# A change to a kernel

A Trainium2 kernel in Tile. Each change is traced through the code before it is run; then its result is given, and at the end why.

## The reference

~~~python
import math
import jax, jax.numpy as jnp
from jax import lax
import numpy as np
D_MODEL = 1024
BATCH = 1
SEQ = 2048
DEPTH = 1
GRID_W = 64
MIX_WIDTH = 2 * D_MODEL
HG_WIDTH = MIX_WIDTH // 2
HG_HEAD_DIM = 128
HG_HEADS = HG_WIDTH // HG_HEAD_DIM
HG_CHUNK = 32
NA_WIDTH = MIX_WIDTH - HG_WIDTH
NA_HEAD_DIM = 64
NA_HEADS = NA_WIDTH // NA_HEAD_DIM
NA_ROWS_MAX = 8
NA_KC = 16
NA_SPAN = 2 * NA_KC
IN_COLS = 5 * HG_WIDTH + 4 * NA_WIDTH
ADA_COLS = 3 * D_MODEL
DEEPNORM_ALPHA = (2 * DEPTH) ** 0.25
DEEPNORM_BETA = (8 * DEPTH) ** -0.25
LN_EPS = 1e-5
RMS_EPS = 1e-6
kernel_name = "hymba_hgrn2_natten_deepnorm_encoder"
def _layernorm(x):
    xf = x.astype(jnp.float32)
    mu = jnp.mean(xf, axis=-1, keepdims=True)
    var = jnp.mean(jnp.square(xf - mu), axis=-1, keepdims=True)
    return (xf - mu) * lax.rsqrt(var + LN_EPS)
def _rmsnorm(x, g):
    xf = x.astype(jnp.float32)
    return xf * lax.rsqrt(jnp.mean(jnp.square(xf), axis=-1, keepdims=True) + RMS_EPS) * g.astype(jnp.float32)
def _hgrn2_lower_bounds(lb_logits):
    p = jax.nn.softmax(lb_logits.astype(jnp.float32), axis=0)
    cs = jnp.cumsum(p, axis=0)
    return cs - cs[0:1]
def _hgrn2_chunk_scan(q, k, v, log_f):
    B, H, S, DK = q.shape
    DV = v.shape[-1]
    C = HG_CHUNK
    N = S // C
    q, k, log_f = (t.reshape(B, H, N, C, DK) for t in (q, k, log_f))
    v = v.reshape(B, H, N, C, DV)
    b = jnp.cumsum(log_f, axis=3)
    b_mid = b[:, :, :, C // 2 - 1:C // 2]
    b_last = b[:, :, :, C - 1:]
    scores = jnp.einsum('bhntd,bhnsd->bhnts', q * jnp.exp(b - b_mid), k * jnp.exp(b_mid - b))
    lower_tri = jnp.tril(jnp.ones((C, C), dtype=bool))
    scores = jnp.where(lower_tri, scores, 0.0)
    o_intra = jnp.einsum('bhnts,bhnsv->bhntv', scores, v)
    q_inter = q * jnp.exp(b)
    k_end = k * jnp.exp(b_last - b)
    decay = jnp.exp(b_last[:, :, :, 0])
    def step(state, xs):
        qc, kc, vc, dc = xs
        o = jnp.einsum('bhtd,bhdv->bhtv', qc, state)
        state = dc[..., None] * state + jnp.einsum('bhtd,bhtv->bhdv', kc, vc)
        return state, o
    xs = tuple(jnp.moveaxis(t, 2, 0) for t in (q_inter, k_end, v, decay))
    _, o_inter = lax.scan(step, jnp.zeros((B, H, DK, DV), q.dtype), xs)
    o = o_intra + jnp.moveaxis(o_inter, 0, 2)
    return o.reshape(B, H, S, DV)
def _hgrn2_branch(q_in, i_in, zf_fw, zf_bw, g_in, lb_fw, lb_bw, norm_g):
    B, S, _ = q_in.shape
    def heads(t):
        return t.astype(jnp.float32).reshape(B, S, HG_HEADS, HG_HEAD_DIM).transpose(0, 2, 1, 3)
    q = heads(q_in)
    v = heads(i_in)
    def direction(z, lb, flip):
        f = heads(lb + (1.0 - lb) * jax.nn.sigmoid(z.astype(jnp.float32)))
        qq, vv = q, v
        if flip:
            f, qq, vv = (jnp.flip(t, axis=2) for t in (f, q, v))
        o = _hgrn2_chunk_scan(qq, 1.0 - f, vv, jnp.log(f))
        return jnp.flip(o, axis=2) if flip else o
    o = direction(zf_fw, lb_fw, False) + direction(zf_bw, lb_bw, True)
    o = _rmsnorm(o.transpose(0, 2, 1, 3), norm_g).reshape(B, S, HG_WIDTH)
    return o.astype(g_in.dtype) * jax.nn.silu(g_in)
def _neighbourhood_attention(q, k, v, rpb):
    B, H, R, W, dh = q.shape
    KR = min(NA_ROWS_MAX, R)
    nqb = W // NA_KC
    qc = jnp.arange(W)
    cs = jnp.clip(qc - NA_KC // 2, 0, W - NA_KC)
    ks = jnp.minimum(cs[::NA_KC], W - NA_SPAN)
    key_cols = ks[:, None] + jnp.arange(NA_SPAN)
    qcols = qc.reshape(nqb, NA_KC)
    cs_b = cs.reshape(nqb, NA_KC)
    kc3 = key_cols[:, None, :]
    col_mask = (kc3 >= cs_b[:, :, None]) & (kc3 < cs_b[:, :, None] + NA_KC)
    col_off = jnp.clip(kc3 - qcols[:, :, None] + NA_KC - 1, 0, 2 * NA_KC - 2)
    col_bias = rpb.astype(jnp.float32)[:, :, col_off]
    scale = NA_HEAD_DIM ** -0.5
    def one_row(r):
        rs = jnp.clip(r - KR // 2, 0, R - KR)
        k_rows = lax.dynamic_slice_in_dim(k, rs, KR, axis=2)
        v_rows = lax.dynamic_slice_in_dim(v, rs, KR, axis=2)
        k_blk = jnp.take(k_rows, key_cols, axis=3)
        v_blk = jnp.take(v_rows, key_cols, axis=3)
        q_row = lax.dynamic_index_in_dim(q, r, axis=2, keepdims=False).reshape(B, H, nqb, NA_KC, dh)
        s = jnp.einsum('bhjqd,bhrjcd->bhjqrc', q_row, k_blk).astype(jnp.float32) * scale
        row_off = rs + jnp.arange(KR) - r + NA_ROWS_MAX - 1
        bias = jnp.take(col_bias, row_off, axis=1).transpose(0, 2, 3, 1, 4)
        s = jnp.where(col_mask[:, :, None, :], s + bias[None], -jnp.inf)
        p = jax.nn.softmax(s.reshape(B, H, nqb, NA_KC, KR * NA_SPAN), axis=-1)
        p = p.reshape(B, H, nqb, NA_KC, KR, NA_SPAN).astype(v.dtype)
        o = jnp.einsum('bhjqrc,bhrjcd->bhjqd', p, v_blk)
        return o.reshape(B, H, W, dh)
    return lax.map(one_row, jnp.arange(R))
def setup_inputs(seed: int = 0) -> dict:
    key = jax.random.key(seed)
    ks = jax.random.split(key, 12)
    f32 = jnp.float32
    x = jax.random.normal(ks[0], (BATCH, SEQ, D_MODEL), f32)
    c = jax.random.normal(ks[1], (BATCH, D_MODEL), f32)
    ada_w = jax.random.normal(ks[2], (DEPTH, D_MODEL, ADA_COLS), f32) * D_MODEL ** -0.5
    ada_b = jax.random.normal(ks[3], (DEPTH, ADA_COLS), f32) * 0.02
    w_in = jax.random.normal(ks[4], (DEPTH, D_MODEL, IN_COLS), f32) * D_MODEL ** -0.5
    lb_logits = jax.random.normal(ks[5], (2, DEPTH, HG_WIDTH), f32)
    hg_norm_g = 1.0 + 0.02 * jax.random.normal(ks[6], (DEPTH, HG_HEAD_DIM), f32)
    rpb = jax.random.normal(ks[7], (DEPTH, NA_HEADS, 2 * NA_ROWS_MAX - 1, 2 * NA_KC - 1), f32) * 0.1
    w_out = jax.random.normal(ks[8], (DEPTH, MIX_WIDTH, D_MODEL), f32) * (MIX_WIDTH ** -0.5 * DEEPNORM_BETA)
    ln_g = 1.0 + 0.02 * jax.random.normal(ks[9], (DEPTH, D_MODEL), f32)
    ln_b = 0.02 * jax.random.normal(ks[10], (DEPTH, D_MODEL), f32)
    return {"x": x, "c": c, "ada_w": ada_w, "ada_b": ada_b, "w_in": w_in, "lb_logits": lb_logits,
            "hg_norm_g": hg_norm_g, "rpb": rpb, "w_out": w_out, "ln_g": ln_g, "ln_b": ln_b}
def reference(x, c, ada_w, ada_b, w_in, lb_logits, hg_norm_g, rpb, w_out, ln_g, ln_b):
    B, S, D = x.shape
    R = S // GRID_W
    lb_fw_all = _hgrn2_lower_bounds(lb_logits[0])
    lb_bw_all = _hgrn2_lower_bounds(lb_logits[1])
    c_act = jax.nn.silu(c)
    split_pts = np.cumsum([HG_WIDTH] * 5 + [NA_WIDTH] * 3).tolist()
    def na_heads(t):
        return t.reshape(B, R, GRID_W, NA_HEADS, NA_HEAD_DIM).transpose(0, 3, 1, 2, 4)
    for l in range(DEPTH):
        mod = c_act @ ada_w[l] + ada_b[l]
        shift, scale, gate = jnp.split(mod, 3, axis=-1)
        h = (_layernorm(x) * (1.0 + scale[:, None, :]) + shift[:, None, :]).astype(x.dtype)
        proj = h @ w_in[l]
        q_h, i_h, zf_fw, zf_bw, g_h, q_n, k_n, v_n, g_n = jnp.split(proj, split_pts, axis=-1)
        y_hg = _hgrn2_branch(q_h, i_h, zf_fw, zf_bw, g_h, lb_fw_all[l], lb_bw_all[l], hg_norm_g[l])
        o_na = _neighbourhood_attention(na_heads(q_n), na_heads(k_n), na_heads(v_n), rpb[l])
        o_na = o_na.transpose(1, 0, 3, 2, 4).reshape(B, S, NA_WIDTH)
        y_na = o_na * jax.nn.silu(g_n)
        y = jnp.concatenate([y_hg, y_na], axis=-1) @ w_out[l]
        z = DEEPNORM_ALPHA * x + gate[:, None, :] * y
        x = (_layernorm(z) * ln_g[l] + ln_b[l]).astype(x.dtype)
    return x
_drawn_inputs = setup_inputs
def setup_inputs(seed=0):
    import zlib
    import numpy as np
    out = dict(_drawn_inputs(seed))
    spreads = {}
    factors = {'ada_b': 4.584, 'hg_norm_g': 68.912, 'rpb': 62.222, 'ln_g': 22.032, 'ln_b': 23.242}
    for name, (base, spread) in spreads.items():
        noise = np.random.default_rng([zlib.crc32(name.encode()), seed]).standard_normal(out[name].shape)
        drawn = base * np.exp(spread * noise) if base else spread * noise
        out[name] = __import__('jax').numpy.asarray(drawn.astype(out[name].dtype))
    for name, factor in factors.items():
        out[name] = (out[name] * factor).astype(out[name].dtype)
    return out
~~~

## The kernel

This version passes the check below. Parts that the changes do not touch are left out, as marked.

~~~python
import math
from contextlib import ExitStack, contextmanager
from itertools import chain
import concourse.bass as bass
import concourse.tile as tile
from concourse import mybir
from concourse.masks import make_identity
from concourse._compat import with_exitstack
F32 = mybir.dt.float32
F32R = mybir.dt.float32r
U32 = mybir.dt.uint32
AF = mybir.ActivationFunctionType
ALU = mybir.AluOpType
PSUM = bass.MemoryType.PSUM
D = 1024
SEQ = 2048
P = 128
KT = D // P
HALF = 1024
GRP = 512
NHEAD = 8
NPAIR = 8
GW = 64
# ... lines 24 to 27 left out
PRI = 1500
RMS_EPS = 1e-6
KS = (0, 8, 24, 32)
WR = 4
AHEAD = 10
@with_exitstack
def body(ctx: ExitStack, tc: tile.TileContext, t):
    nc = tc.nc
    dve, act, pool, pe = nc.vector, nc.scalar, nc.gpsimd, nc.tensor
    dma = nc.sync.dma_start
# ... lines 38 to 41 left out
    hp = main.enter_context(tc.tile_pool(name="hp", bufs=1))
    wp = main.enter_context(tc.tile_pool(name="wp", bufs=2))
# ... lines 44 to 46 left out
    def psum_phase(name, psb, pmap={}):
        with tc.tile_pool(name="p" + name, bufs=1, space=PSUM, reuse_waits="tile") as q:
# ... lines 49 to 51 left out
    def phase(name, bufs, smap={}):
        with tc.tile_pool(name=name, bufs=1, reuse_waits="tile") as p:
            cur.update(pool=p, bufs=bufs, smap=smap)
            yield
    def dram(name, shape, dt=F32):
        if name in t:
            return t[name]
        return nc.dram_tensor(name, shape, dt, kind="Internal").ap()
    yq = [dram(f"yq{i}", (16, P, 512)) for i in range(4)]
    part_d = dram("part_d", (12, P, 512))
    gate_d = dram("gate_d", (8, P))
    c_d = dram("c_d", (D,))
    hs = [dram(f"hs{k}", (P, 2, HALF)) for k in range(KT)]
# ... lines 65 to 72 stand in the diff
    tedge = dram("tedge", (NPAIR, 3, 16, 15, 2, 32))
    tint = dram("tint", (NPAIR, 3, 16, 22, 2, 32))
    cnt = [0]
    def nm(s):
        cnt[0] += 1
        return f"{s}_{cnt[0]}"
    def tl(tag, dt=F32, shape=None):
        if tag in cur["smap"]:
            tag = cur["smap"][tag]
            return sh.tile([P, 512], dt, tag=tag, name=nm(tag), bufs=SH[tag])
        return cur["pool"].tile([P, 512] if shape is None else shape, dt, tag=tag, name=nm(tag), bufs=cur["bufs"].get(tag, 1))
    def y_store(i, tok, yv, dma=dma):
# ... lines 85 to 88 left out
    def ps(tag="mx"):
        if tag == "pj":
            return pp.tile([P, 512], F32, tag=tag, name=nm("pj"))
        tag = cur["map"].get(tag, tag)
        return cur["psum"].tile([P, 512], F32, tag=tag, name=nm("ps"), bufs=cur["ps"][tag])
# ... lines 94 to 107 left out
    mod = {}
# ... lines 109 to 114 left out
        act.activation(r, c8, AF.Exp, scale=-1.0)
# ... lines 116 to 133 left out
    def gate_load(m):
        if m == 0:
            mod["h"] = [short(), short()]
            for i in range(2):
                dma(mod["h"][i], c_d[i * 512:(i + 1) * 512].rearrange("(o n) -> o n", o=1).to_broadcast([P, 512]))
        mod[m] = [tl("x"), tl("x")]
        for i in range(2):
            dma(mod[m][i], t["ada_g"][m][:, i * 512:(i + 1) * 512])
    def gate_sum(m):
        at = adab[:, 16 + m:17 + m]
        for i, dst in enumerate((gsum[:, m:m + 1], gatec[:, m:m + 1])):
            w = mod[m][i]
            pinned(dve.tensor_tensor_reduce(w, w, mod["h"][i], scale=1.0, scalar=at, op0=ALU.mult, op1=ALU.add, accum_out=dst))
            at = dst
        if m == KT - 1:
            dma(gate_d.rearrange("m p -> p m"), gatec)
# ... lines 150 to 155 left out
        act.activation(dst, l, AF.Exp, scale=-0.5)
# ... lines 157 to 161 left out
        xs = []
# ... lines 163 to 169 left out
    def x_stat(mv, xs, i, pin=lambda x: x):
        st = cp.tile([P, 2, 6], F32, tag="bnst", name=nm("bnst"), bufs=4)
        for a in range(2):
            pin(dve.bn_stats(st[:, a, :], xs[i][a]))
        dve.bn_aggr(mv[:, i, :], st)
    def x_rates(mv):
        r = cp.tile([P, 4], F32, tag="xr", name=nm("xr"), bufs=2)
        rstd_of(r, mv[:, :, 1])
        b = cp.tile([P, 4], F32, tag="xb", name=nm("xb"), bufs=2)
        dve.scalar_tensor_tensor(b, mv[:, :, 0], -1.0, r, op0=ALU.mult, op1=ALU.mult)
        return mv, r, b
    def x_mv():
        return cp.tile([P, 4, 2], F32, tag="xmv", name=nm("xmv"), bufs=2)
    def x_stats(xs, pin=lambda x: x):
        mv = x_mv()
        for i in range(4):
            x_stat(mv, xs, i, pin)
        return x_rates(mv)
    def x_scale(xs, how, a, on_act=2, rows=range(4), pin=lambda x: x):
# ... lines 189 to 199 left out
    def h_high(pt, k, hi, early=False):
        tmp = short()
        act.activation(tmp, pt, AF.Identity, scale=scale1[:, k:k + 1], bias=shift[:, k:k + 1])
# ... lines 203 to 209 left out
        dve.tensor_tensor(lo, tmp, hi, op=ALU.subtract)
    hts = {}
# ... lines 212 to 217 left out
        his, los = [], []
        with tc.high_priority(offset=pri):
            for i in range(nb):
                raw = raws() if raws else wp.tile([P, 512], F32, tag="wraw", name=nm("wr"), bufs=WR)
# ... lines 222 to 225 left out
                    hi = wp.tile([P, 512], F32R, tag="whi", name=nm("wh"), bufs=4)
                    lo = wp.tile([P, 512], F32R, tag="wlo", name=nm("wl"), bufs=4)
# ... lines 228 to 232 left out
    def proj_mm(pz, his, los, g, k):
        wh = his[k // 4][:, (k % 4) * P:(k % 4 + 1) * P]
        wl = los[k // 4][:, (k % 4) * P:(k % 4 + 1) * P]
        for n, (a, b) in enumerate(((wh, hts[g, k, 0]), (wh, hts[g, k, 1]), (wl, hts[g, k, 0]))):
            pe.matmul(pz, a, b, start=(k == 0 and n == 0), stop=(k == KT - 1 and n == 2))
    def vproj(src, dst, half, feed=None, fine=False):
        his, los = feed.take(4) if feed else load_split(lambda i: src[:, i * 512:(i + 1) * 512], 4)
        for t2 in range(2):
            pzs = [ps("pj"), ps("pj")]
# ... lines 242 to 269 left out
        pinned(dve.tensor_tensor(lbt, lg, lg, op=ALU.subtract))
# ... lines 271 to 291 left out
        act.activation(e, e, AF.Exp, scale=-1.0)
    def rms_out(u, g, o_sb, sg, tok, rest=False):
# ... lines 294 to 306 left out
        act.activation(r, pss, AF.Ln, scale=1.0 / 128.0, bias=eps_rms)
        act.activation(r, r, AF.Exp, scale=-0.5)
        dve.tensor_mul(r, r, o_sb)
        yv = tl("t")
        dve.tensor_tensor(yv, r, sg, op=ALU.mult)
# ... lines 312 to 314 left out
    HCOL = (("f", 2048), ("b", 3072), ("q", 0), ("i", 1024), ("g", 4096))
    KUS = 0.68
    def hgrn_dense(u, half, bygroup=False, reload=None, feed=None):
        st = {"e": {}, "q": {}, "v": {}, "sg": {}}
# ... lines 319 to 344 left out
        for gs in ((0,), (1,)) if bygroup else ((0, 1),):
# ... lines 346 to 349 left out
                    pz = ps("pj")
# ... lines 351 to 362 left out
    HTOT = 2 * len(HCOL) * KT * KUS
# ... lines 364 to 415 left out
            pu = ps("pu")
# ... lines 417 to 495 left out
            po = ps("po")
# ... lines 497 to 551 left out
        for _ in tail:
# ... lines 553 to 555 left out
    def hgrn_tail(u, half, sgs, ubs, decs, qibs, os_, decb_all):
        R = None
# ... lines 558 to 563 left out
        for g in (1, 0):
            po = os_[g]
            pend = []
            for b in range(3, -1, -1):
# ... lines 568 to 577 left out
                R = rn
# ... lines 579 to 624 left out
        for hh in range(2):
# ... lines 626 to 643 left out
    def bias_pair(p):
        src = nb_d[p * 15:(p + 1) * 15].rearrange("r (q m) -> r q m", m=64)
        pinned(dma(tint[p].rearrange("j q r h k -> r (j q) (h k)")[7:15], src[3:11]))
        pinned(dma(tedge[p].rearrange("j q r h k -> r (j q) (h k)"), src))
    JT = (0, 1, 1, 2)
    def table_ap(tab, nrow, jt, nq, row0, n):
        base = tab[jt, 0, row0, 0, 0:1]
        return bass.AP(tab.tensor, base.offset, [[64, nq], [nrow * 64, 16], [1, n * 64]])
    def load_bias(p, j, kind, pin=lambda x: x):
        bt = tl("bias", shape=[P, cur["bias"], 2, 32])
        bf = bt.rearrange("p a h k -> p (a h k)")
        jt = JT[j]
        if kind == "mid":
            pin(nc.gpsimd.dma_start(bf, table_ap(tint[p], 22, jt, 8, 0, 15)))
        elif kind == "top":
            dma(bf[0:64, 0:11 * 64], table_ap(tint[p], 22, jt, 4, 4, 11))
            dma(bf[64:128, 0:8 * 64], table_ap(tedge[p], 15, jt, 4, 4, 8))
            pool.memset(bf[64:128, 8 * 64:11 * 64], BIG)
        else:
            pool.memset(bf[0:64, 0:4 * 64], BIG)
            nc.gpsimd.dma_start(bf[0:64, 4 * 64:12 * 64], table_ap(tedge[p], 15, jt, 4, 0, 8))
            nc.gpsimd.dma_start(bf[64:128, 0:12 * 64], table_ap(tint[p], 22, jt, 4, 4, 12))
        return bt
# ... lines 667 to 683 left out
        with tc.high_priority(offset=PRI):
# ... lines 685 to 687 left out
    NCOL = (("q", 5120), ("k", 6144), ("g", 8192))
    NCOL0 = (("k", 6144), ("q", 5120), ("g", 8192))
    def evac(pt):
        raw = tl("raw")
        with tc.high_priority(offset=PRI):
            act.activation(raw, pt, AF.Copy)
        return raw
    class Feed:
        def __init__(self, cts):
            self.cts, self.raws, self.tiles = cts, [], []
        def load(self, n):
            while len(self.raws) < min(n, len(self.cts)):
                wv = t["w_in"][self.cts[len(self.raws)]]
                with tc.high_priority(offset=PRI):
                    self.raws.append([])
                    for i in range(2):
                        raw = wp.tile([P, 512], F32, tag="wraw", name=nm("wr"), bufs=WR)
                        dma(raw, wv[:, i * 512:(i + 1) * 512])
                        self.raws[-1].append(raw)
        def split(self, n):
            self.load(n)
            while len(self.tiles) < min(n, len(self.cts)):
                self.tiles.append(([], []))
                for raw in self.raws[len(self.tiles) - 1]:
                    hi = wp.tile([P, 512], F32R, tag="whi", name=nm("wh"), bufs=4)
                    lo = wp.tile([P, 512], F32R, tag="wlo", name=nm("wl"), bufs=4)
                    tc.keep_in_program_order(act.activation(hi, raw, AF.Copy))
                    dve.tensor_tensor(lo, raw, hi, op=ALU.subtract)
                    for x, y in zip(self.tiles[-1], (hi, lo)):
                        x.append(y)
    class Chunks:
        def __init__(self, srcs):
            self.srcs, self.raws, self.tiles, self.taken, self.due = srcs, [], [], 0, []
        def load(self, n):
            while len(self.raws) < min(n, len(self.srcs)):
                with tc.high_priority(offset=PRI):
                    raw = wp.tile([P, 512], F32, tag="wraw", name=nm("wr"), bufs=WR)
                    dma(raw, self.srcs[len(self.raws)])
                    self.raws.append(raw)
        def split(self, ahead=WR):
            n = len(self.tiles)
            if n == len(self.srcs):
                return
            raw = self.raws[n]
            hi = wp.tile([P, 512], F32R, tag="whi", name=nm("wh"), bufs=4)
            lo = wp.tile([P, 512], F32R, tag="wlo", name=nm("wl"), bufs=4)
            pinned(act.activation(hi, raw, AF.Copy))
            dve.tensor_tensor(lo, raw, hi, op=ALU.subtract)
            self.tiles.append((hi, lo))
            self.load(n + 1 + ahead)
        def free(self, lag=2):
            self.due.append(lag)
        def tick(self):
            self.due = [n - 1 for n in self.due]
            while self.due and self.due[0] <= 0:
                self.due.pop(0)
                self.split()
        def take(self, n):
            self.taken += n
            return Part(self, self.taken - n, 0), Part(self, self.taken - n, 1)
    class Part:
        def __init__(self, feed, at, s):
            self.feed, self.at, self.s = feed, at, s
        def __getitem__(self, i):
# ... lines 752 to 787 stand in the diff
            for gs in ((0,), (1,)) if bygroup else ((0, 1),):
                for n, c in NCOL:
                    if feed:
# ... lines 791 to 794 left out
                        his, los = feed.tiles[i]
                    else:
                        wv = t["w_in"][(c + p * P) // P]
                        his, los = early.pop() if early else load_split(lambda i: wv[:, i * 512:(i + 1) * 512], 2)
                    for g in gs:
                        pz = ps("pj")
# ... lines 801 to 808 left out
    NLEN = 2 * len(NCOL) * KT * KUS
    VLEN = 8 * 2.9
# ... lines 811 to 814 left out
    TILE = ((0, 11), (4, 15), (12, 15), (20, 12))
# ... lines 816 to 818 left out
    KC, KW = (0, 8, 24, 40), (24, 32, 32, 24)
# ... lines 820 to 824 left out
              [(1, 3, 2), (2, 3, 2), (0, 3, 2), (3, 3, 2)], [(0, 2, 1), (3, 2, 1), (0, 2, 2), (3, 2, 2)]])
    keysets = []
    class Prep:
        def __init__(self, p, half, raws):
            self.p, self.half, self.raws = p, half, raws
            self.first = half and p == 0
# ... lines 831 to 840 stand in the diff
            return self.bk[n] if R == 1 else self.raws[n][R - 2]
        def q(self, R):
            raw = self.src("q", R)
            rv = raw.rearrange("p (r j c) -> p j r c", j=4, c=16)[:, :, ::-1, :]
            a, b = tl("Q", F32R), tl("Q", F32R)
            av, bv = (z.rearrange("p (j r c) -> p j r c", j=4, c=16) for z in (a, b))
            keep = pinned if raw is self.bk.get("q") or self.keep else lambda x: x
# ... lines 848 to 852 left out
        def k(self, i):
            a, b, src, off = KPIECE[self.half][i]
            n = (b - a) * GW
            raw = (self.bk[src] if src in self.bk else self.raws["k"][src])[:, off:off + n]
            o = slice(a * GW, b * GW)
            top, bot = slice(0, 64), slice(64, 128)
            keys = keysets[self.p % len(keysets)]
            keep = pinned if src in self.bk or self.keep else lambda x: x
            for z, x, y in (("KA", top, bot), ("KB", bot, top)):
                z = keys[z]
                keep(act.activation(z[x, o], raw[x], AF.Copy))
                (pinned if self.first and i < 3 else lambda x: x)((nc.gpsimd.dma_start if self.half else dma)(z[y, o].bitcast(F32), z[x, o].bitcast(F32)))
                dve.tensor_tensor(keys["KL"][x, o], raw[x], z[x, o], op=ALU.subtract)
        def v(self, c, tag=None):
            vt = tl(tag or ("V2" if c > 4 else "V"))
            for i, (j, R, e) in enumerate(VROWS[self.half][c]):
                row, n = (TILE[R][0] + e * crows(R, j), crows(R, j))
                n = min(n, TILE[R][0] + TILE[R][1] - row) if j in (0, 3) else n
                src = nv_d[self.p // 2][row * GW + KC[j], self.p % 2 * P:self.p % 2 * P + 1]
                ins = dma(vt[0:n * KW[j], i * P:(i + 1) * P], bass.AP(src.tensor, src.offset, [[GW * 256, n], [256, KW[j]], [1, P]]))
# ... lines 873 to 875 left out
        def gate(self, R):
            raw = self.src("g", R)
            sg = tl("sg")
            keep = pinned if raw is self.bk.get("g") or self.keep else lambda x: x
            keep(act.activation(sg, raw, AF.Exp, scale=-1.0))
            sigmoid(sg)
            dve.tensor_tensor(sg, raw, sg, op=ALU.mult)
            self.sg[R] = sg
# ... lines 884 to 892 stand in the diff
                self.gate(0)
        def table(self, kind, j):
            key = kind, JT[j]
            if key not in self.bias:
                self.bias[key] = load_bias(self.p, j, kind, pinned if self.first else lambda x: x)
            return self.bias[key]
    class Natten:
        def __init__(self, st):
            self.st, self.p, self.half = st, st.p, st.half
            self.r_base = KBASE[self.half]
            self.po, self.left = {}, {}
            self.order = [(R, j) for R in ((1, 2, 3) if self.half else (0,)) for j in range(4)]
# ... lines 905 to 909 left out
            scs = [ps("sc"), ps("sc")]
# ... lines 911 to 970 left out
                self.po[R] = ps("po")
# ... lines 972 to 992 left out
    def prep_now(st):
        if st.p == 7:
            return {1: [(st.k, 3), (st.gate, 1)], 2: [(st.k, 4), (st.v, 7)], 4: [(st.table, "bot", 0), (st.gate, 2), (st.v, 5)], 5: [(st.q, 3), (st.v, 6)],
                    6: [(st.table, "bot", 1)], 7: [(st.table, "bot", 3)], 8: [(st.gate, 3)]}
        return {0: [(st.k, 3), (st.k, 4)], 1: [(st.q, 3), (st.gate, 2)], 2: [(st.v, 7), (st.v, 5), (st.v, 6)], 4: [(st.gate, 3), (st.table, "bot", 0)],
                6: [(st.table, "bot", 1)], 7: [(st.table, "bot", 3)]}
    def prep_next(st):
        return {0: [(st.fetch, "q")], 1: [(st.fetch, "k0")], 2: [(st.fetch, "k1")], 3: [(st.fetch, "g")], 4: [(st.q, 1)], 5: [(st.k, 0)],
# ... lines 1001 to 1007 stand in the diff
            now, later = prep_now(st), prep_next(nxt) if nxt else {}
        else:
            now, later = {0: [(st.table, "top", 3)]}, first_next(nxt) if nxt else {}
        extra = extra or {}
        for i, (R, j) in enumerate(n.order):
# ... lines 1013 to 1032 left out
    def turn(pipe, n):
        if len(pipe) >= n:
            m, r, j, ss = pipe[-n]
            pipe[-n][3] = m.turned(r, j, ss)
    SH = {"e": 8, "q": 4, "vt": 4, "gt": 2, "sg": 4, "bk": 4}
    HPS = ({"tr": 1, "pu": 1, "pa": 1, "pb": 1, "po": 2}, {"ss": "po", "pc": "po"})
    NPS = {"sc": 2, "pt": 2, "po": 2}
    HB = {"c": 3, "qi0": 1, "qi1": 2, "v": 2, "pm": 1, "ub": 1, "Sf": 5, "Sb": 5, "pd": 1, "dec": 4, "decb": 1, "dsuf": 1, "g": 3, "ei": 1, "de": 2, "ke": 1, "kx": 1, "qx": 1, "x": 4, "t": 2, "cl": 4, "rh": 1, "rl": 1}
# ... lines 1041 to 1048 stand in the diff
        dma(adab, t["ada_b"])
        ws = [([], []) for _ in NCOL0]
        wraw = [[tl("raw"), tl("raw")] for _ in NCOL0]
        feed = Chunks(first_srcs())
# ... lines 1053 to 1055 left out
        def w_split(i, a):
            hi, lo = tl(f"w{i}", F32R), tl("w2l" if i == 2 else f"w{i}", F32R)
# ... lines 1058 to 1062 left out
        xs, mvs, how, pts, tmps = {0: x_load(0)}, {0: x_mv()}, {}, {}, {}
# ... lines 1064 to 1084 left out
        def scale(g, a, n, rows=range(4)):
# ... lines 1086 to 1091 left out
        jobs = {
            (0, 0): [(w_split, 2, 0), (feed.split, 0)],
            (0, 1): [(mod_sum, 2), (feed.split, 0), (scale, 0, 1, 4), (mod_sum, 3)],
            (0, 2): [(mod_sum, 4)],
            (0, 3): [(w_split, 0, 1), (w_split, 1, 1), (w_split, 2, 1), (feed.split, 0)],
            (0, 4): [(mod_sum, 5), (mod_sum, 6)],
# ... lines 1098 to 1104 left out
        xs[1], mvs[1] = x_load(1, (0, 1)), x_mv()
# ... lines 1106 to 1109 left out
        xs[1] += x_load(1, (2, 3))
        acc = {(0, 0): ps("sc"), (1, 0): ps("sc"), (2, 0): ps("po")}
        values = vproj(t["w_v"][0], nv_d[0], 0, feed, True)
        rows = {n: [None, None] for n, _ in NCOL0}
# ... lines 1114 to 1120 stand in the diff
                hi, lo = (w[:, o:o + 512] for o in (a * 512, D + a * 512))
                act.activation(hi, fraw[a], AF.Copy)
                fourth[0].append(hi)
                fourth[1].append(lo)
# ... lines 1125 to 1127 left out
        def fourth_mm(pz, k, low):
            wh, wl = (w[k // 4][:, (k % 4) * P:(k % 4 + 1) * P] for w in fourth)
# ... lines 1130 to 1142 left out
        for n, (g, k) in enumerate(order):
            if (g, k) == (0, 7):
                pz = ps("po")
# ... lines 1146 to 1153 left out
            def ahead():
                if nxt:
                    turn_(*nxt)
                    high(*nxt)
                    low(*nxt)
# ... lines 1159 to 1170 left out
                acc.update({(2, 1): ps("po"), (0, 1): ps("sc"), (1, 1): ps("sc")})
# ... lines 1172 to 1176 left out
            if (g, k) == (0, 7):
# ... lines 1178 to 1183 left out
                first = evac(pz)
                next(values)
            else:
                next(values, None)
            if g:
                feed.tick()
# ... lines 1190 to 1203 stand in the diff
            st.v(c)
        pipe, xs = [], {}
        def rows(g):
            xs[g] = x_load(2 + g)
        how = {}
        def stats(g):
            how[g] = x_stats(xs[g], pinned)
        def scale(g, a):
            x_scale(xs[g], how[g], a, pin=pinned)
        def piece(g, k):
            a, b = short(F32R), short(F32R)
            h_piece(xs[g], k, a, b)
# ... lines 1216 to 1222 stand in the diff
        slots[5].append((lower_bounds,))
        for g, i in ((0, 11), (1, 22)):
            slots[i].append((rows, g))
            slots[i + 1].append((stats, g))
            slots[i + 2 - g].append((scale, g, 0))
# ... lines 1228 to 1247 stand in the diff
                wv = t["w_in"][NCOL[0][1] // P]
                early.append(load_split(lambda i: wv[:, i * 512:(i + 1) * 512], 2))
            yield x
        yield from dense
# ... lines 1252 to 1259 left out
    def weave(mix, dense, total, steps, last=0, ahead=0.0, rest=False):
        got, done, cum = [], [0.0], 0.0
        def upto(x):
            while done[0] < x and not got:
                try:
                    done[0] += next(dense)
                except StopIteration as e:
                    got.append(e.value)
# ... lines 1268 to 1276 left out
        if last:
            for i, _ in enumerate(tail):
                upto(total * (share + (1 - share) * (i + 1) / last))
        upto(1e5 if rest else 1e9)
        return tail, None if rest else got[0]
    h_alloc()
# ... lines 1283 to 1291 stand in the diff
                hts[g, k, s] = hp.tile([P, GRP], F32R, tag=f"h{g}_{k}_{s}", name=nm("h"))
                dma(hts[g, k, s].bitcast(F32), hs[k][:, s, g * GRP:(g + 1) * GRP])
    with psum_phase("h", *HPS), phase("h", HB, SMH), tc.manual_schedule(engines={mybir.EngineType.PE}):
        hgrn_init()
        tail = iter(())
        for i in range(16):
            half, u = divmod(i, 8)
            if i < 15:
                nxt = hgrn_dense((i + 1) % 8, (i + 1) // 8, i in (6, 7), reload if i == 6 else None)
# ... lines 1301 to 1324 left out
    def y_raw(tt, q, dma=dma):
        raw = wp.tile([P, 512], F32, tag="wraw", name=nm("yr"), bufs=WR)
# ... lines 1327 to 1329 left out
        raw = y_raw(tt, q)
        hi = wp.tile([P, 512], F32R, tag="whi", name=nm("yh"), bufs=4)
        lo = wp.tile([P, 512], F32R, tag="wlo", name=nm("yl"), bufs=4)
        act.activation(hi, raw, AF.Copy)
        eng.tensor_tensor(lo, raw, hi, op=ALU.subtract)
# ... lines 1335 to 1343 left out
                hi = wp.tile([P, 512], F32R, tag="whi", name=nm("yh"), bufs=4)
                lo = wp.tile([P, 512], F32R, tag="wlo", name=nm("yl"), bufs=4)
# ... lines 1346 to 1349 left out
        kk = slice(i * P, (i + 1) * P)
        yh, yl = yhl
        wh, wl = wo[q * 4 + i, n]
# ... lines 1353 to 1355 left out
    def part_mm(tt, bank="pj"):
        pz = ps(bank)
# ... lines 1358 to 1379 left out
        raw = tl(tag)
# ... lines 1381 to 1386 left out
        hi, lo = w2.get((name, i)) or w2_tiles(name, i, tag)
        act.activation(hi, w2raw[name, i], AF.Copy)
        dve.tensor_tensor(lo, w2raw[name, i], hi, op=ALU.subtract)
# ... lines 1390 to 1402 left out
        def __init__(self, a, b, cst):
            self.tt, self.part, self.cst = (a, b), a < 12, cst
            self.raw, self.hl, self.xt, self.st, self.mv, self.ran = {}, {}, {}, {}, {}, set()
        def fetch(self, name):
            for m, a, q in self.RAWS.get(name, ()):
                self.raw[m] = wp.tile([P, 512], F32, tag="wraw", name=nm("yr"), bufs=WR)
# ... lines 1409 to 1413 left out
                dve.tensor_tensor(r["S1"][:, SR], r["21"][:, SR], r["22a"][:, SR], op=ALU.add)
# ... lines 1415 to 1421 left out
            hi = wp.tile([P, 512], F32R, tag="whi", name=nm("yh"), bufs=4)
            lo = wp.tile([P, 512], F32R, tag="wlo", name=nm("yl"), bufs=4)
# ... lines 1424 to 1427 left out
            self.X, self.Y, self.Z, self.V = ps("X"), ps("Y"), ps("Z"), ps("V")
# ... lines 1429 to 1434 left out
        def three(self, bank, hl, kk, w, start=False, stop=False):
# ... lines 1436 to 1523 left out
    NE = 7
# ... lines 1525 to 1528 left out
        st = st0
# ... lines 1530 to 1532 left out
        for _ in range(4):
# ... lines 1534 to 1724 left out
~~~

## The check

Each version is built for the chip and then run in the instruction-level simulator with its race detector on. The run must end, and the outputs must be finite and agree with the reference within bounds. A version can fail by a data race, a semaphore race, a deadlock, NaN or inf, wrong values, a read of memory that it has not written, or a refusal by the build. The simulator fills memory that was never written with NaN and refuses most reads of bytes that still belong to an earlier tile. Tile gives a tile its slot at its first write; tiles of one tag take their slots in the order in which the code first writes them, while other ready work may be reordered; a deadlock over slots is found when the kernel is built.

## Change 1, to the kernel above

~~~diff
--- before.py
+++ after.py
@@ -65,8 +65,8 @@
     op_d = [dram(f"op{i}", (P, HALF)) for i in range(NHEAD)]
     qb_d = [dram(f"qb{i}", (P, 2, HALF)) for i in range(NHEAD)]
     sg_d = [dram(f"sgd{i}", (P, HALF)) for i in range(NHEAD)]
-    nq_d = [dram(f"nq{i}", (P, 512)) for i in range(NPAIR)]
-    nk_d = [dram(f"nk{i}", (P, 768)) for i in range(NPAIR)]
+    nq_d = [dram(f"nq{i}", (P, HALF)) for i in range(NPAIR)]
+    nk_d = [dram(f"nk{i}", (P, HALF)) for i in range(NPAIR)]
     nv_d = [dram(f"nv{i}", (SEQ, 256)) for i in range(4)]
     ng_d = [dram(f"ng{i}", (P, 512)) for i in range(NPAIR)]
     nb_d = dram("nb_d", (120, 3072))
@@ -752,36 +752,39 @@
             return self.feed.tiles[self.at + i][self.s]
     def first_srcs():
         r = [t["w_v"][0][:, i * 512:(i + 1) * 512] for i in range(4)]
-        for u in range(1, 8):
-            if u % 2 == 0:
-                r += [t["w_v"][u // 2][:, i * 512:(i + 1) * 512] for i in range(4)]
-            r += [t["w_in"][c // P + u][:, i * 512:(i + 1) * 512] for _, c in NCOL0 for i in range(2)]
+        r += [t["w_in"][NCOL0[2][1] // P + 1][:, i * 512:(i + 1) * 512] for i in range(2)]
+        return r + [t["w_v"][1][:, i * 512:(i + 1) * 512] for i in range(4)]
+    SECOND = (2, "v2", 3, 4, 5, "v3", 6, 7)
+    def second_srcs():
+        r = []
+        for x in SECOND:
+            if x in ("v2", "v3"):
+                r += [t["w_v"][int(x[1])][:, i * 512:(i + 1) * 512] for i in range(4)]
+            else:
+                r += [t["w_in"][NCOL0[2][1] // P + x][:, i * 512:(i + 1) * 512] for i in range(2)]
         return r + [t["w_in"][c // P][:, i * 512:(i + 1) * 512] for _, c in HCOL for i in range(2)]
-    def first_stream(st, feed):
-        if st.p % 2 == 0:
-            for _ in vproj(t["w_v"][st.p // 2], nv_d[st.p // 2], 0, feed):
+    def gate_stream(st, feed, gs):
+        his, los = feed.take(2)
+        for g in gs:
+            pz = ps("pj")
+            for k in range(KT):
+                proj_mm(pz, his, los, g, k)
+                if k == KT - 1:
+                    st.raws["g"][g] = evac(pz)
+                    st.piece("g", g)
+                if g == 1 and k % 4 == 3:
+                    feed.free()
                 feed.tick()
-                yield 2.9
-        todo = []
-        for n, c in NCOL0:
-            his, los = feed.take(2)
-            for g in range(2):
-                if st.raws[n][g]:
-                    todo = [(n, g)]
-                    continue
-                pz = ps("pj")
-                for k in range(KT):
-                    proj_mm(pz, his, los, g, k)
-                    if k == KT - 1:
-                        st.raws[n][g] = evac(pz)
-                        todo = [(n, g)]
-                    if g == 1 and k % 4 == 3:
-                        feed.free()
+                yield KUS
+    def second_stream(preps, feed):
+        for x in SECOND:
+            if x in ("v2", "v3"):
+                for _ in vproj(t["w_v"][int(x[1])], nv_d[int(x[1])], 0, feed):
                     feed.tick()
-                    if k == 1 and todo:
-                        st.piece(*todo.pop())
-                    yield KUS
-        st.piece(*todo.pop())
+                    yield 2.9
+            else:
+                yield from gate_stream(preps[x], feed, (0, 1))
+        return (yield from hgrn_dense(0, 0, feed=feed))
     def natten_stream(p, half, feed=None, bygroup=False, early=None):
         raws = {n: [None, None] for n, _ in NCOL}
         def gen():
@@ -831,10 +834,15 @@
             self.keep = half and p in (0, 7)
             self.Q, self.V, self.sg, self.bias, self.bk = {}, {}, {}, {}, {}
         def fetch(self, name):
-            store, n0, n1 = {"q": (nq_d, 0, 512), "g": (ng_d, 0, 512), "k0": (nk_d, 0, 512), "k1": (nk_d, 512, 768)}[name]
+            store, n0, n1 = {"q": (nq_d, 512, 1024), "g": (ng_d, 0, 512), "k0": (nk_d, 256, 768), "k1": (nk_d, 768, 1024)}[name]
             raw = tl("bk")
             dma(raw[:, 0:n1 - n0], store[self.p][:, n0:n1])
             self.bk[name] = raw
+        def fetch_top(self):
+            for n, g, store, n0, n1 in (("k", 0, nk_d, 0, 512), ("q", 0, nq_d, 0, 512), ("k", 1, nk_d, 512, 768)):
+                raw = tl("bk")
+                dma(raw[:, 0:n1 - n0], store[self.p][:, n0:n1])
+                self.raws[n][g] = raw
         def src(self, n, R):
             if self.half == 0:
                 return self.raws[n][0]
@@ -884,9 +892,9 @@
         def piece(self, n, g):
             if n == "k":
                 self.k(g)
-                dma(nk_d[self.p][:, 256:768] if g else nk_d[self.p][:, 0:256], self.raws[n][g] if g else self.raws[n][g][:, 256:512])
+                dma(nk_d[self.p][:, 512:1024] if g else nk_d[self.p][:, 256:512], self.raws[n][g] if g else self.raws[n][g][:, 256:512])
             elif g:
-                dma({"q": nq_d, "g": ng_d}[n][self.p], self.raws[n][g])
+                dma(nq_d[self.p][:, 512:1024] if n == "q" else ng_d[self.p], self.raws[n][g])
             elif n == "q":
                 self.q(0)
             else:
@@ -1001,7 +1009,8 @@
                 6: [(st.v, 0), (st.v, 1), (st.v, 2)], 7: [(st.q, 2)], 8: [(st.k, 1), (st.k, 2), (st.table, "mid", 0)],
                 10: [(st.v, 3), (st.v, 4), (st.table, "mid", 1)], 11: [(st.table, "mid", 3)] + ([(st.gate, 1)] if st.p < 7 else [])}
     def first_next(st):
-        return {0: [(st.v, 0)], 1: [(st.table, "top", 0), (st.v, 1)], 2: [(st.v, 2)], 3: [(st.table, "top", 1)]}
+        return {0: [(st.fetch_top,), (st.v, 0)], 1: [(st.table, "top", 0), (st.v, 1), (st.k, 0)], 2: [(st.v, 2), (st.k, 1), (st.q, 0)],
+                3: [(st.table, "top", 1)]}
     def natten_woven(st, nxt, pipe, extra=None, finish=False):
         n = Natten(st)
         if st.half:
@@ -1041,8 +1050,10 @@
     SB_ = {"ada": 4, "x": 16, "nb": 1}
     NB0 = {"V": 6, "pbuf": 4, "pt": 4, "yv": 1, "bias": 3, "x": 8, "s": 3}
     NB1 = {"V": 6, "pbuf": 4, "pt": 4, "bias": 3, "Q": 6}
+    SA_ = {"pu": 6}
+    SMA = {"raw": "e", "c": "q", "whole": "sg", "part": "vt", "vo": "vt", "T": "gt", "wr": "bk"}
     SMS = {"raw": "e", "s": "sg", "w0": "bk", "w1": "q", "w2": "vt", "w2l": "gt", "vo": "vt"}
-    SM0 = {"raw": "e", "Q": "q", "sg": "sg", "e": "e", "q": "q", "vo": "vt", "gt": "gt"}
+    SM0 = {"bk": "bk", "raw": "e", "Q": "q", "sg": "sg", "e": "e", "q": "q", "vo": "vt", "gt": "gt"}
     SMH = {"V0": "gt", "e": "e", "q": "q", "vo": "vt", "gt": "gt", "sg": "sg", "raw": "e", "bk": "bk"}
     SM1 = {"raw": "e", "sg": "sg", "vo": "vt", "yv": "vt", "bk": "bk", "V2": "q", "wr": "vt", "wr2": "gt", "wr3": "bk"}
     def startup():
@@ -1114,7 +1125,7 @@
         order = [(g, k) for g in range(2) for k in range(KT)]
         fourth, fraw = ([], []), [tl("raw"), tl("raw")]
         for a in range(2):
-            dma(fraw[a], t["w_in"][NCOL0[0][1] // P + 1][:, a * 512:(a + 1) * 512])
+            dma(fraw[a], t["w_in"][NCOL0[2][1] // P + 1][:, a * 512:(a + 1) * 512])
         def fourth_split():
             w = tl("ada", F32R, [P, 2 * D])
             for a in range(2):
@@ -1190,14 +1201,127 @@
         for _ in values:
             pass
         return rows, feed, first
-    def first_half(raws, feed, first):
-        st = Prep(0, 0, raws)
-        with tc.issue_after(mod["hi"].ins):
-            for n, g in (("k", 0), ("q", 0), ("q", 1), ("g", 1)):
-                st.piece(n, g)
-        with tc.issue_after(mod["vo"].ins):
-            st.piece("k", 1)
-            st.piece("g", 0)
+    AB = {"11": (0, 0), "12": (0, 4), "21": (1, 0), "22": (1, 4)}
+    def block_of(name, k, s):
+        if name in AB:
+            g, k0 = AB[name]
+            return hts[g, k0 + k, s]
+        return sums[name, k, s]
+    sums = {}
+    def sum_piece(k):
+        whole = {}
+        for name in ("21", "22", "11", "12"):
+            a = tl("whole")
+            pool.tensor_tensor(a, block_of(name, k, 0), block_of(name, k, 1), op=ALU.add)
+            whole[name] = a
+        for name, x, y, op in (("S1", "21", "22", ALU.add), ("S2", "S1", "11", ALU.subtract), ("S3", "11", "21", ALU.subtract), ("S4", "12", "S2", ALU.subtract)):
+            w = tl("part")
+            dve.tensor_tensor(w, whole[x], whole[y], op=op)
+            whole[name] = w
+            hi, lo = (tl(f"{name}_{k}_{s}", F32R) for s in range(2))
+            act.activation(hi, w, AF.Copy)
+            dve.tensor_tensor(lo, w, hi, op=ALU.subtract)
+            sums[name, k, 0], sums[name, k, 1] = hi, lo
+    class Pair:
+        ORDER = (("11", "B11"), ("S2", "T2"), ("12", "B21"), ("S3", "T3"), ("S1", "T1"), ("22", "T4"), ("S4", "B22"))
+        def __init__(self, cols, out):
+            self.cols, self.out = cols, out
+            self.raw, self.w = {}, {}
+        def load(self, odd):
+            with tc.high_priority(offset=PRI):
+                for n in ("B11", "B12", "B22", "B21"):
+                    ct, h = self.cols[n[2] == "2"], n[1] == "2"
+                    raw = tl("wr") if odd else wp.tile([P, 512], F32, tag="wraw", name=nm("wr"), bufs=WR)
+                    dma(raw, t["w_in"][ct][:, h * 512:(h + 1) * 512])
+                    self.raw[n] = raw
+        def combine(self, n):
+            r = self.raw
+            if n in ("T1", "T2"):
+                r[n] = tl("T")
+                x, y = {"T1": ("B12", "B11"), "T2": ("B22", "T1")}[n]
+                pool.tensor_tensor(r[n], r[x], r[y], op=ALU.subtract)
+            elif n == "T3":
+                pool.tensor_tensor(r["B12"], r["B22"], r["B12"], op=ALU.subtract)
+                r[n] = r["B12"]
+            else:
+                pool.tensor_tensor(r["T2"], r["B21"], r["T2"], op=ALU.subtract)
+                r[n] = r["T2"]
+        def prepare(self, j):
+            n = self.ORDER[j][1]
+            for m in {0: ("T1", "T2"), 2: ("T3",), 4: ("T4",)}.get(j, ()):
+                self.combine(m)
+            hi = wp.tile([P, 512], F32R, tag="whi", name=nm("wh"), bufs=4)
+            lo = wp.tile([P, 512], F32R, tag="wlo", name=nm("wl"), bufs=4)
+            act.activation(hi, self.raw[n], AF.Copy)
+            dve.tensor_tensor(lo, self.raw[n], hi, op=ALU.subtract)
+            self.w[j] = hi, lo
+        def product(self, j):
+            if j in (0, 4):
+                self.X = ps("sc")
+            if j in (1, 5):
+                self.Y = ps("po")
+            bank = self.Y if j in (1, 3, 5) else self.X
+            wh, wl = self.w.pop(j)
+            name = self.ORDER[j][0]
+            for k in range(4):
+                kk = slice(k * P, (k + 1) * P)
+                hh, hl = (block_of(name, k, s) for s in range(2))
+                for n, (a, b) in enumerate(((wh, hh), (wh, hl), (wl, hh))):
+                    pe.matmul(bank, a[:, kk], b, start=(j in (0, 1, 4, 5) and k == 0 and n == 0), stop=(k == 3 and n == 2), skip_group_check=True)
+            with tc.high_priority(offset=PRI):
+                if j == 0:
+                    self.p1 = tl("pu")
+                    act.activation(self.p1, bank, AF.Copy)
+                elif j in (1, 3):
+                    u = tl("pu")
+                    dve.tensor_tensor(u, bank, self.p1, op=ALU.add)
+                    self.u2, self.u3 = (u, None) if j == 1 else (self.u2, u)
+                else:
+                    c = tl("c")
+                    if j == 2:
+                        act.activation(c, bank, AF.Copy)
+                    else:
+                        dve.tensor_tensor(c, bank, self.u2 if j == 6 else self.u3, op=ALU.add)
+                    i, g = {2: (0, 0), 4: (1, 1), 5: (0, 1), 6: (1, 0)}[j]
+                    dma(self.out[i][:, g * GRP:(g + 1) * GRP], c)
+    def dense_half(preps, feed, first, second):
+        def ahead():
+            preps[1].raws["g"][0] = first
+            yield from gate_stream(preps[1], feed, (1,))
+            for _ in vproj(t["w_v"][1], nv_d[1], 0, feed):
+                feed.tick()
+                yield
+        col = dict(NCOL0)
+        pairs = [Pair((col["k"] // P + u, col["q"] // P + u), (nk_d[u], nq_d[u])) for u in range(1, 8)]
+        for i, _ in enumerate(ahead()):
+            if i in (0, 4, 8, 10):
+                sum_piece((0, 4, 8, 10).index(i))
+            if i == 8:
+                pairs[0].load(0)
+        pairs[1].load(1)
+        jobs = [(pr, j) for pr in pairs for j in range(7)]
+        AHD = 2
+        for n in range(AHD):
+            jobs[n][0].prepare(jobs[n][1])
+        for n, (pr, j) in enumerate(jobs):
+            if n + AHD < len(jobs):
+                jobs[n + AHD][0].prepare(jobs[n + AHD][1])
+            pr.product(j)
+            if j == 3 and n // 7 + 2 < len(pairs):
+                pairs[n // 7 + 2].load(n // 7 % 2)
+            if n == len(jobs) - 5:
+                second.load(WR)
+            if n >= len(jobs) - 2:
+                second.split(0)
+            if n % 4 == 3 and 2 <= n // 4 + 1 < 8:
+                bias_pair(n // 4 + 1)
+    def first_half(preps, feed):
+        st = preps[0]
+        for n, g in (("k", 0), ("k", 1), ("q", 0), ("g", 0), ("q", 1), ("g", 1)):
+            st.piece(n, g)
+        preps[1].piece("g", 0)
+        for _ in range(WR - 2):
+            feed.split(0)
         for j in (0, 1):
             st.table("top", j)
         for c in range(3):
@@ -1216,7 +1340,6 @@
             dma(hs[k][:, 0, g * GRP:(g + 1) * GRP], a.bitcast(F32))
             dma(hs[k][:, 1, g * GRP:(g + 1) * GRP], b.bitcast(F32))
         slots = {i: [] for i in range(32)}
-        slots[0].append((bias_pair, 1))
         for m in range(8):
             slots[2 + m].append((gate_load, m))
             slots[4 + m].append((gate_sum, m))
@@ -1228,20 +1351,27 @@
             slots[i + 5 - g].append((scale, g, 1))
             for k in range(KT):
                 slots[i + 3 - g + k].append((piece, g, k))
-        for u in range(2, 8):
-            slots[4 * u - 6].append((bias_pair, u))
+        got, done = [], [0.0]
+        dense = second_stream(preps, feed)
+        def upto(x):
+            while done[0] < x and not got:
+                try:
+                    done[0] += next(dense)
+                except StopIteration as e:
+                    got.append(e.value)
+        total, first = 6 * 2 * KT * KUS + 2 * VLEN + HTOT, 16.0
+        feed.load(WR + 4)
+        upto(first)
+        cum = 0
         for w in range(8):
             extra = {i: slots[4 * w + i] for i in range(4)}
-            if w < 7:
-                nxt = Prep(w + 1, 0, {n: [None, None] for n, _ in NCOL})
-                if w == 0:
-                    nxt.raws["k"][0] = first
-                dense, total, steps = first_stream(nxt, feed), NLEN + (0 if w % 2 == 0 else VLEN) - (0 if w else KT * KUS), 8
-            else:
-                nxt, dense, total, steps = None, hgrn_dense(0, 0, feed=feed), HTOT, 10
-            r = weave(natten_woven(st, nxt, pipe, extra, w == 7), dense, total, steps, ahead=0 if w else AHEAD * KUS)[1]
+            nxt = preps[w + 1] if w < 7 else None
+            for c in natten_woven(st, nxt, pipe, extra, w == 7):
+                cum += c
+                upto(first + (total - first) * cum / 66)
             st = nxt
-        return r
+        upto(1e9)
+        return got[0]
     def border_dense(dense, early):
         for i, x in enumerate(vstream(0)):
             if i == 6:
@@ -1283,9 +1413,13 @@
     with psum_phase("n0", NPS), tc.manual_schedule(engines={mybir.EngineType.PE}):
         with phase("st", SB_, SMS), tc.manual_schedule(engines={getattr(mybir.EngineType, e) for e in ("PE", "SP", "Activation", "DVE")}):
             raws, feed, first = startup()
+        with phase("sa", SA_, SMA):
+            preps = [Prep(u, 0, raws if u == 0 else {n: [None, None] for n, _ in NCOL}) for u in range(8)]
+            second = Chunks(second_srcs())
+            dense_half(preps, feed, first, second)
         with phase("n0", NB0, SM0):
             natten_init(4, 0)
-            st = first_half(raws, feed, first)
+            st = first_half(preps, second)
     def reload(g):
         for k in range(KT):
             for s in range(2):
~~~

### Trace

1. Hunks, in order.
   - `nq_d` and `nk_d` grow to `HALF` columns.
   - `first_srcs` shrinks to 10 chunks. `second_srcs`, `gate_stream` and `second_stream` replace `first_stream`.
   - `fetch` offsets move, and `fetch_top` loads k0, q0 and k1 into tag `bk`.
   - `piece` stores at the new offsets.
   - `first_next` gains fetch, k and q jobs.
   - `SA_` and `SMA` are added, and `SM0` gains `bk`.
   - `fraw` now loads the unit-1 gate weight.
   - `sum_piece`, `Pair` and `dense_half` compute k and q of units 1 to 7 by seven block products, in banks `sc` and `po`.
   - `first_half` is rewritten, and `slots[0].append((bias_pair, 1))` and the loop over units 2 to 7 are removed.
   - A phase `sa` is opened between `st` and `n0`.

2. Algebra. T1=B12-B11, T2=B22-T1, T3=B22-B12, T4=B21-T2. S1=A21+A22, S2=S1-A11, S3=A11-A21, S4=A12-S2.
   - j=0 leaves P1 in X. j=2 adds A12·B21 there, giving C11, stored at (0,0).
   - j=1 gives Y=S2T2 and u2=Y+p1. j=3 adds S3T3, giving u3.
   - j=4 gives S1T1+u3=C22 at (1,1). j=5 gives A22T4+u3=C21 at (0,1). j=6 adds S4B22 to X, and with u2 this is C12 at (1,0).
   - All four are right.

3. Accumulation flags. `start` is set for j in (0,1,4,5), each on a freshly taken bank, and j=2,3,6 continue in the same bank. The PSUM page of the Trainium skill says a matmul without the first flag adds where the bit is set, and that reading a partial sum in between is allowed when synchronised. Tile orders the reads of `bank` against the next products. Closed.

4. Are in-place operands still needed? T3 overwrites B12 at prepare 2, after T1 read it at prepare 0. T4 overwrites T2 at prepare 4, after the split of T2 at prepare 1. B22 is kept until prepare 6. Pool touches SBUF only. Closed.

5. Slots in `sa`.
   - Even pairs use four `wraw`, odd pairs four `bk`. The load at j=3 waits for the release made by prepare 6, which depends on none of those loads.
   - `pu` needs 3 per pair against 6. `c` needs 4 per pair against four `q`, each freed by its store.
   - `whole` takes 4 per piece, all released within the piece.
   - `T` takes 2 per pair, both done by prepare 5 of the same pair.
   - `X` and `Y` each take two banks per pair.
   - No cycle.

6. Space in `sa`. The sums are 4·4·2=32 tiles of 2 KiB, or 64 KiB, plus `pu` 12 KiB. `st` holds `ada` 4·8 KiB, `x` 32 KiB and `nb`, whose shape is left out. The constant pools and the limit in force are also left out, so the total cannot be formed and nothing is concluded from it.

7. Does `feed` run short? Chunks 0-3 are v0, 4-5 the unit-1 gate, 6-9 v1. `gate_stream` with `(1,)` frees at k=3 and k=7, which replaces two tiles. The last of v1's four splits falls due on the tick after v1's first yield. Before the change v2 followed unit 1's gate with exactly those counts, and the `vproj` access order is left out. `second_srcs` lists chunks in the order of `SECOND`, then HCOL, as `second_stream` takes them. `second` has 4 splits and `load(WR + 4)` before the first further split, so `self.raws[n]` exists. Closed on the counts.

8. Are v2, v3 and the gates emitted in time? The stream costs are v2 done at 34.1, gate 5 at 66.7, v3 at 89.9, gate 7 at 111.7, total 166.1. If the yields sum to about 66, w=3 begins near 16+150·24/66=70.6 and w=5 near 107. Unit 4 first reads `nv_d[2]` in w=3, and unit 6 reads `nv_d[3]` in w=5. Both come after their writers. At most four `sg` tiles are live (for example gates 1 to 4 at the end of w=1) against four slots.

9. Tag `q` near the end. The hgrn q column's first group ends near 138.9, cum about 54, while unit 6 holds two Q tiles and unit 7's two come just after. The second group's evacuation waits for unit 6's scores. The second group can use another bank until about cum 56.5, when those scores already stand earlier in PE order. The number of `pj` banks is left out, so this stays only a possible concern.

10. Stores and fetches agree. Unit 0 writes `nk_d` 256:512 and 512:1024, and units 1 to 7 write 0:1024. `fetch` reads 256:768 and 768:1024, q 512:1024. `fetch_top` reads 0:512 and 512:768 of units 1 to 7 only. `ng_d` is written by `piece("g", 1)` for every unit.

11. Who writes the bias tables now? `bias_pair(p)` is the printed writer of `tint[p]` rows 7:15 and of all of `tedge[p]`. Removed are `slots[0].append((bias_pair, 1))` and the loop for 2 to 7. The replacement is `if n % 4 == 3 and 2 <= n // 4 + 1 < 8: bias_pair(n // 4 + 1)`, with n from 0 to 48:
   - n=3 gives 1, refused by `2 <=`.
   - n=7 gives 2, n=11 gives 3, n=15 gives 4, and so on to n=27 giving 7.
   - n=31 gives 8, refused.

   So units 2 to 7 are covered and unit 1 is not. No added line calls it for 1.

12. Is the unit-1 table read? In w=0, `nxt = preps[1]`, and `first_next` holds `(st.table, "top", 0)` at step 1. That reaches `load_bias(1, 0, "top")`, which reads `table_ap(tint[1], 22, jt, 4, 4, 11)`, rows from 4 on through 7 and up, and `table_ap(tedge[1], 15, jt, 4, 4, 8)`. `tedge` is an Internal DRAM tensor whose printed writer is `bias_pair`. Unit 0's call must stand in left-out startup lines. Those lines are unchanged, and the old code still needed its own call for unit 1 one step before this read. A left-out call for unit 1 would have made the removed line redundant.

13. Consequence. The DMA copies never-written DRAM into unit 1's bias tile, in w=0, with no schedule that avoids it. Those bytes are NaN fill, so the scores and the softmax of unit 1 would be NaN if the read itself were let through.

14. Ranking. The missing `bias_pair(1)` is certain on every schedule and is met early. Steps 6 and 9 are unproven. The forecast is a failure by a read of never-written memory, with NaN as the way it might be reported instead.

Verdict before the run: it reads memory that it has not written, or goes out of bounds (chance of passing: 9 in 100).

### Result

The version produced NaN or inf.

~~~text
NonfiniteError: tint has 32768 nan elements, 72.72727272727273%
~~~

## Trying a fix

Steps 11 to 13 found it. The message names `tint`, not `tedge`: the "top" load's 64 by 11*64 slice has 45056 elements. Its rows 7 to 14, which `bias_pair(1)` should write, are 64*8*64 = 32768, or 8/11. The lower bound `2 <=` must admit 1.

~~~diff
--- before.py
+++ after.py
@@ -1314,5 +1314,5 @@
             if n >= len(jobs) - 2:
                 second.split(0)
-            if n % 4 == 3 and 2 <= n // 4 + 1 < 8:
+            if n % 4 == 3 and 1 <= n // 4 + 1 < 8:
                 bias_pair(n // 4 + 1)
     def first_half(preps, feed):
~~~

At n=3 the loop now calls `bias_pair(1)`, which writes `tint[1]` rows 7 to 14 and all of `tedge[1]` before the code reads either. It adds two pinned DMAs and no tile, so slots and space are unchanged. `nb_d` is likely filled in startup, as the call for unit 2 needs too. The build already passed; a later race, or wrong values from the seven-product sums, could have been hidden. A pass is likely. Chance of passing: 83 in 100.

The patched version passed the check.

The run confirms that the call for unit 1 was what the check lacked; it was not run on a chip. The patch cures the fault and gives up no part of the change. "must admit 1" is too strong: putting back `slots[0].append((bias_pair, 1))` would likely mend it too. That `nb_d` is filled in startup was a guess at left-out lines.

## Why change 1 failed

Bytes must be written before they are read, and the simulator's unwritten memory is NaN: the rule comes from the check and the code. Before the change `slots[0]` protected these lines, one step ahead of the table's first read in `first_next`. On a chip, by the code, the part of unit 1's bias that comes from the unwritten rows would be whatever that DRAM held.

The trace in hindsight. The cause was forecast rightly, and step 11 decided it. The report came as NaN, which steps 13 and 14 had named only as the alternative to a refused read. Step 12 inferred that left-out code makes no call for unit 1; the NaN count supports that. One detail of step 7 is false: before the change `first_srcs` put `t["w_v"][1]`, the trace's v1, after unit 1's gate, not v2; its counts do not depend on that. Steps 6, 8 and 9 lean on left-out lines. The failing version had already passed the build, which finds a deadlock over slots, and the patched version passed the whole check, so the doubts of steps 6 and 9 did not come true.

To carry over. When a per-unit table-building call moves from listed slots into a loop guard, list the units that the guard admits against the units that the old calls covered, and against the first reader of each table.
